# A change to a kernel

A Trainium2 kernel in raw Bass. Each change is traced through the code before it is run; then its result is given, and at the end why.

## The inputs

From the reference program:

~~~python
D_MODEL = 1024
BATCH = 1
SEQ = 256
DEPTH = 1
MIX_WIDTH = D_MODEL
HEAD_DIM = 64
SWA_Q_HEADS = 8
SWA_KV_HEADS = 2
SWA_GROUP = SWA_Q_HEADS // SWA_KV_HEADS
WINDOW = 128
BLOCK = 128
DIFF_HEADS = 4
DIFF_VDIM = 2 * HEAD_DIM
Q_BLOCK = 128
SWA_Q_COLS = SWA_Q_HEADS * HEAD_DIM
SWA_KV_COLS = SWA_KV_HEADS * HEAD_DIM
DIFF_QK_COLS = DIFF_HEADS * 2 * HEAD_DIM
DIFF_V_COLS = DIFF_HEADS * DIFF_VDIM
IN_COLS = SWA_Q_COLS + 2 * SWA_KV_COLS + 2 * DIFF_QK_COLS + DIFF_V_COLS
SWA_OUT = SWA_Q_HEADS * HEAD_DIM
DIFF_OUT = DIFF_HEADS * DIFF_VDIM
MEM_LEN = 256
CROSS_HEADS = 4
CROSS_HEAD_DIM = D_MODEL // CROSS_HEADS
D_FF = 4 * D_MODEL
ROPE_THETA = 10000.0
NORM_EPS = 1e-5
DEPTH_2 = 2
D_FF_2 = 2816
N_EVEN = (DEPTH_2 + 1) // 2
N_ODD = DEPTH_2 // 2
N_ADA = 9
EPS = 1e-6
NEG_INF = -1e30
CONV_WIDTH = 512
CONV_GROUPS = 8
CONV_TAPS = 3
MLA_HEADS = 8
MLA_NOPE = 64
MLA_ROPE = 32
MLA_V = 64
Q_LORA = 256
KV_LORA = 128
HY_IN = 3 * CONV_WIDTH + Q_LORA + KV_LORA + MLA_ROPE
def setup_inputs(seed=0):
    out = dict(first_inputs(seed))
    for name, value in second_inputs(seed + 1).items():
        if name != "x":
            out[name + "_2"] = value
    return out
def setup_inputs(seed=0):
    import zlib
    import numpy as np
    out = dict(_drawn_inputs(seed))
    spreads = {}
    factors = {'g_mix': 3.006,
     'sinks': 7.919,
     'lambda_q1': 3.711,
     'lambda_k2': 8.0,
     'g_diff': 4.324,
     'g_cross': 8.0,
     'g_mem': 8.0,
     'g_mlp': 3.185,
     'g_final': 2.747,
     'norm_g_2': 5.022,
     'final_g_2': 8.43,
     'hy_q_norm_2': 60.353,
     'hy_kv_norm_2': 64.0,
     'nsa_cmp_pe_2': 57.976,
     'nsa_gate_b_2': 64.0,
     'nsa_cmp_w1_2': 3.115}
    for name, (base, spread) in spreads.items():
        noise = np.random.default_rng([zlib.crc32(name.encode()), seed]).standard_normal(out[name].shape)
        drawn = base * np.exp(spread * noise) if base else spread * noise
        out[name] = __import__('jax').numpy.asarray(drawn.astype(out[name].dtype))
    for name, factor in factors.items():
        out[name] = (out[name] * factor).astype(out[name].dtype)
    return out
~~~

## The kernel

This version passes the check below. Parts that the changes do not touch are left out, as marked.

~~~python
import itertools
import math
from contextlib import ExitStack
import numpy as np
import concourse.bass as bass
from concourse import mybir
F32 = mybir.dt.float32
F32R = mybir.dt.float32r
I32 = mybir.dt.int32
ALU = mybir.AluOpType
ACT = mybir.ActivationFunctionType
AX = mybir.AxisListType
P = 128
S = 256
NT = S // P
D = 1024
KC = D // P
# ... lines 18 to 23 left out
RING = 3
# ... lines 25 to 38 left out
NC = (S - 32) // 16 + 1
G_MIX, G_CROSS, G_MEM, G_MLP, NORM_G, C_COL, Q_NORM, KV_NORM, CONV_W = 0, 8, 16, 24, 32, 80, 88, 90, 91
G_DIFF = CONV_W + 12
N_PRM = G_DIFF + 1
class Turns:
    def __init__(self):
        self.who = []
# ... lines 46 to 56 left out
class Plan:
    def __init__(self, A):
        self.A = A
        self.T, self.U = Turns(), Turns()
# ... lines 61 to 67 left out
        self.stages = []
# ... lines 69 to 77 left out
        self.n_squares = {"A": 0, "D": 0}
# ... lines 79 to 100 left out
        self.slots.append(dict(n=WIDE if self.wide else RING, zc=self.zc_left))
        return len(self.units) - 1
    def tick(self, done, upto=None, most=1):
        self.ticks.append((done, upto, most, []))
        return self.ticks[-1][3]
# ... lines 106 to 123 left out
    def stage(self, kind, **kw):
        kw["kind"] = kind
        self.stages.append(kw)
        return kw
    def rounds(self, n, who):
        return [self.T.add(w) for w in (who if isinstance(who, (list, tuple)) else [who] * n)]
    def nested(self, plan):
        outer, self.stages = self.stages, []
        plan()
        inner, self.stages = self.stages, outer
        return [("stage", st) for st in inner]
    def linear(self, w, K, N, dst, name, chunk0=0, side=None, tables=False, flush=None, lhs="a",
# ... lines 136 to 143 left out
        for c0, w_, to in blocks:
# ... lines 145 to 148 left out
            for k0 in range(0, kcs, per):
# ... lines 150 to 157 left out
                splits = self.tick(u - 1) if new and not (head and n_unit == 0) else []
# ... lines 159 to 181 left out
        return dict(w=wv, gate=gate, k0=k0, banks=[2 * ((last + 1 + nb) % 2) for nb in range(2)],
                    taken=[last - 1 + nb for nb in range(2)])
# ... lines 184 to 192 left out
    def out_rest(self, o):
# ... lines 194 to 201 left out
        splits = self.tick(us[0] - 1, us[1] + 2, 2)
        low = dict(splits=splits, skip=1)
        host = self.stage("out_rest", us=us, banks=o["banks"], acc0=acc0, ev=ev, k0=k0, left=self.left[k0:k0 + 4], first=o["splits"],
                          splits=splits)
        return dict(acc0=acc0, low=low, host=host, banks=[[o["banks"][nb] + tt for nb in range(2)] for tt in range(NT)], gate=o["gate"])
    def edge(self, acc, scale=None, shift=None, eps=1e-6, mod=None, rescale=False, last=False):
        st = dict(acc=acc, scale=scale, shift=shift, eps=eps, mod=mod, last=last)
# ... lines 209 to 211 left out
        kinds = [("g", 1e-5), ("x", eps)] if rescale else [("x", eps)]
        for key, e in kinds:
            st[key] = dict(n=self.norms, eps=e, squares=[[0, 0], [0, 0]])
# ... lines 215 to 222 stand in the diff
        for tt, h in itertools.product(range(NT), range(2)):
            for key in ("added", "gained") if rescale else ("added",):
                self.x_ready += acc is not None
                st[key][tt][h] = self.x_ready
# ... lines 227 to 233 left out
        for who in "AD":
# ... lines 235 to 244 left out
        st["first"] = self.tick(0, 0) if acc is None else []
        st["late"], st["b"] = self.tick(a - 2 if a else 0, a + 2), a + 1
        st["low"] = (acc or {}).get("low")
        st["turns"] = [self.rounds(2, ["D", "A"])]
        self.edge_open = self.stage("edge", **st)
# ... lines 250 to 256 stand in the diff
        st = dict(n=n, src=src, width=width, scale=scale, shift=shift, chunk0=chunk0, eps=eps, to=to,
                  turn=len(self.T.who), need=self.last_fill)
        for who in "AD":
            self.n_squares[who] += 1
        self.n_rstd += 2
        st.update(squares=dict(self.n_squares), rstd=[self.n_rstd - 1, self.n_rstd])
# ... lines 263 to 265 left out
        for who in "AD":
# ... lines 267 to 269 left out
    def norm_turn(self, st, col0=0, width=None, **to):
        st = dict(st, col0=col0, width=width or st["width"], lo0=self.norm_rounds, hi0=self.n_hi, **to)
# ... lines 272 to 289 left out
        return self.stage(kind, rounds=r, after=self.last_fill, **kw)
# ... lines 291 to 347 left out
    def mlp(self, kind, w_up, w_down, n, hb, gate, name):
# ... lines 349 to 376 left out
        for j in range(n):
# ... lines 378 to 404 left out
            if 0 < j < n - 1:
                for i, nk in enumerate(downs):
# ... lines 407 to 409 left out
                    e.append(("down", dict(k0=k0, base=last_base, nk=nk, u=u, t=t_last, tts=(0, 1),
                                            splits=self.tick(u - 1, None, 1 + (j == 2)),
# ... lines 412 to 420 left out
        self.stage("mlp", mlp=kind, steps=steps, n=n, hb=hb, name=name, acc0=acc0, left=list(self.left),
                   r0=self.r_done - NT * n)
        return dict(acc0=acc0, low=low, host=host, banks=[[2 * tt + nb for nb in range(2)] for tt in range(NT)],
                    gate=gate and (self.n_gates, gate[2]))
    def mlp_tail(self, j, down_unit, downs, t_last, fills, last_base, base, hid_turn):
        e, low, host = [], dict(splits=None, skip=0), {}
        def down(u, i, t, base, tts, free, final=False, nbs=(0, 1), **kw):
            e.append(("down", dict(dict(k0=sum(downs[:i]), base=base, nk=downs[i], u=u, t=t, tts=tts, free=free,
                                        splits=[], final=final, nbs=nbs), **kw)))
# ... lines 430 to 457 left out
        for tt in range(NT):
# ... lines 459 to 464 left out
        self.used[us[0]] = ("acc", self.acc_done - 2)
        self.used[us[1]] = ("acc", self.acc_done)
        return e, low, host
def make_plan(A):
    p = Plan(A)
# ... lines 470 to 476 stand in the diff
        mem.append(p.norm_stats("mem", D, ("prm", G_MEM), eps=1e-5))
# ... lines 478 to 489 left out
    def attend(which, turned, w, gate, nest, k0=0, late=None):
# ... lines 491 to 513 left out
    late = {}
# ... lines 515 to 519 left out
        late[4] = p.keys_turned
# ... lines 521 to 530 left out
    acc = p.out_rest(out[0])
    p.wide, p.zc_left = True, (p.groups[-1]["fill"], 0)
    p.edge(acc, ("prm", G_MLP), eps=1e-5)
    acc = p.mlp("relu2", A["w_up"][0], A["w_down"][0], N1, HB1, None, "mlp")
    for layer in range(2):
        p.edge(acc, ("mod", 0), (layer, 0), mod=(layer, 0), rescale=layer == 0)
        acc = p.mlp("swiglu", A["ff_w13_2"][layer, 0], A["ff_w2_2"][layer, 0], N2, HB2, (layer, 2, 0.5), f"ff{layer}0")
# ... lines 538 to 584 left out
            def rows():
                p.turned("w_nsa", 1, ["A"])
                turned.extend(p.keys_turned)
                p.stage("cmp_rows", after=p.last_fill, keys=turned[0])
# ... lines 589 to 628 left out
        acc = p.mlp("swiglu", A["ff_w13_2"][layer, 1], A["ff_w2_2"][layer, 1], N2, HB2, (layer, 8, 0.5), f"ff{layer}1")
    p.edge(acc, eps=1e-6, last=True)
# ... lines 631 to 648 left out
    first = len(p.groups)
# ... lines 650 to 676 left out
def build(nc, A, out):
    p = make_plan(A)
    ctx = ExitStack()
    with ctx:
        def sb(name, shape, dt=F32):
            return ctx.enter_context(nc.sbuf_tensor(name, [P] + shape, dt))
        def sem(name):
            return ctx.enter_context(nc.semaphore(name))
# ... lines 685 to 691 left out
        xn = sb("xn", [NT, D])
        aT = sb("aT", [KC, S], F32R)
        aTl = sb("aTl", [KC, S], F32R)
        with nc.sbuf_tensor("zc", [P, NT, 2048], F32) as zc:
# ... lines 696 to 701 left out
        kz = sb("kz", [12, S])
# ... lines 703 to 707 left out
        prm_rows, ab_rows, pe_rows = prow[:, 0, :], prow[:, 1:3, :], prow[:, 3, :]
        asum = prow[:, :, :].rearrange("p a b -> p (a b)")
        ident = sb("ident", [P])
# ... lines 711 to 718 left out
        prm = sb("prm", [N_PRM])
# ... lines 720 to 722 left out
        cact = sb("cact", [KC])
# ... lines 724 to 738 left out
        ss = sb("ss", [p.norms, NT, 2])
        ms = sb("ms", [2, NT])
        rstd = sb("rstd", [p.norms, NT])
        mhalf = sb("mhalf", [8])
# ... lines 743 to 753 left out
        kcz = sb("kcz", [2, 2 * NC])
# ... lines 755 to 763 left out
        def tbank(n):
            return ps[:, 6 + n % 2, :]
        def sbank(g):
            return ps[:, 2 * (g % 2):2 * (g % 2) + 2, :].rearrange("p a b -> p (a b)")
        w_raw = [sem(f"w_raw{i}") for i in range(RING)]
        w_hi, w_lo, w_used, acc_done = sem("w_hi"), sem("w_lo"), sem("w_used"), sem("acc_done")
        w_half = sem("w_half")
        ada_loaded, ada_sum = [sem(f"ada_loaded{i}") for i in range(2)], sem("ada_sum")
        ada_mid, ada_red, quad_set = sem("ada_terms"), sem("ada_blocks_summed"), sem("quad_set")
        t_ready, t_act, t_dve = sem("t_ready"), sem("t_act"), sem("t_dve")
        u_ready, u_act, u_dve = sem("u_ready"), sem("u_act"), sem("u_dve")
# ... lines 775 to 780 stand in the diff
        ss_act, ss_dve, rstd_ready = sem("ss_act"), sem("ss_dve"), sem("rstd_ready")
        root_ready, back_ready = sem("root_ready"), sem("back_root_ready")
        xn_act, xn_dve, xt_ready = sem("xn_act"), sem("xn_dve"), sem("turned_scaled")
        xg_ready, out_act, out_dve = sem("xg_ready"), sem("out_act"), sem("out_dve")
        nhi_ready, nlo_ready = sem("norm_hi_ready"), sem("norm_lo_ready")
        x_ready = sem("x_ready")
        z_roped, v_done, g_done = sem("z_roped"), sem("vector_steps"), sem("pool_steps")
        s_ready, s_taken, m_ready = sem("scores_ready"), sem("scores_taken"), sem("max_ready")
        p_ready, p_mixed, o_stored = sem("probs_ready"), sem("probs_mixed"), sem("o_stored")
        r_ready = sem("act_part_ready")
        dn_ss, dn_r, dn_done = sem("diff_ss"), sem("diff_rstd"), sem("diff_normed")
# ... lines 792 to 797 left out
        T, U = p.T, p.U
        first_stage = p.stages[0]
# ... lines 800 to 802 left out
        def wait_emptied(eng, turns, n, j=0):
            n_ = n(j if isinstance(j, int) else 2)
            for who, s in (("A", t_act if turns is T else u_act), ("D", t_dve if turns is T else u_dve)):
                if who in turns.who[n_]:
                    eng.wait_ge(s, at(j, lambda j: turns.emptied(who, n(j))))
# ... lines 808 to 925 left out
        def words(u):
            _, a, b, _ = p.units[u]
            return a * b
        def hi_of(u):
            slot = p.slots[u]["slot"]
            return (whi[:, slot, :] if slot < RING else wide[:, 0, :])[:, 0:words(u)]
        def lo_of(u):
            slot = p.slots[u]["slot"]
            return (wlo[:, slot, :] if slot < RING else wide[:, 1, :])[:, 0:words(u)]
        def raw_of(u):
            return raw[:, u % RING, 0:words(u)]
# ... lines 937 to 945 left out
        def split_hi(act, units):
            for u in units:
                wait_hi(act, u)
                act.activation(hi_of(u), raw_of(u), ACT.Copy).then_inc(w_hi, 1)
        def split_hi_half(act, units, i, first=None):
            for u in units:
                n = words(u) // 2
                c = slice(n * i, n * i + n)
                if i == 0:
                    wait_hi(act, u)
                ins = act.activation(hi_of(u)[:, c], raw_of(u)[:, c], ACT.Copy)
                if i:
                    ins.then_inc(w_hi, 1)
                elif first is not None:
                    ins.then_inc(first, 1)
        def split_lo(dve, units):
            for u in units:
                dve.wait_ge(w_hi, u + 1)
# ... lines 964 to 970 stand in the diff
            for tt in range(NT):
                sy.dma_start(x[:, tt], A["x"][0, tt * P:(tt + 1) * P, :]).then_inc(x_loaded[tt], 16)
# ... lines 973 to 978 stand in the diff
                dst = raw[:, slot, 0:a * b].rearrange("p (a b) -> p a b", a=a)
                ap = src(None)
                if len(ap.shape) == 4:
                    dst = dst.rearrange("p a (s f) -> p a s f", s=2)
                    for s in range(2):
                        sy.dma_start(dst[:, :, s, :], ap[:, :, s, :]).then_inc(w_raw[slot], 16)
                else:
                    sy.dma_start(dst, ap).then_inc(w_raw[slot], 16)
            for tt in range(NT):
                for h in range(2):
                    if (tt, h) == (1, 0):
                        sy.wait_ge(out_dve, 1)
# ... lines 991 to 995 left out
        def _(pe):
# ... lines 997 to 1000 left out
            def turn(t, items, rows=P):
                wait_free(pe, T, lambda j: t)
                for k, (src, col, kp) in enumerate(items):
                    m = src.shape[-1]
                    last = pe.transpose(tbank(t)[0:m, col:col + kp], src, ident[0:kp, 0:kp])
                last.then_inc(t_ready, 1)
            def use(u, j=0):
                pe.wait_ge(w_lo, at(j, lambda j: u(j) + 1))
            def warm(n):
                for _ in range(n):
# ... lines 1011 to 1022 stand in the diff
                def some(r, tt):
                    for k in range(min(2, nch - 2 * r)):
                        last = pe.transpose(tbank(st["rounds"][r])[:, k * S + tt * P:k * S + (tt + 1) * P],
                                            dst[:, tt, (c0 + 2 * r + k) * P:(c0 + 2 * r + k + 1) * P], ident[:, :])
                    return last
                pe.wait_ge(xn_act, st["xn"]["A"])
                early = range(min(2, len(st["rounds"])))
                for r in early:
                    wait_free(pe, T, lambda j: st["rounds"][r])
                    some(r, 0)
                pe.wait_ge(xn_dve, st["xn"]["D"])
                for r, t in enumerate(st["rounds"]):
                    if r not in early:
                        wait_free(pe, T, lambda j: t)
                        some(r, 0)
                    some(r, 1).then_inc(t_ready, 1)
            def edge_turns(st, tt):
                for q, (t, who, s) in enumerate(zip(st["turns"][tt], "DA", (xn_dve, xn_act))):
                    pe.wait_ge(s, st["xn"][who][tt])
# ... lines 1042 to 1052 stand in the diff
                kind, n = st["left"][k]
                if kind == "edge":
                    pe.wait_ge(nlo_ready, n + 3 * tt)
                elif kind == "tile":
                    wait_emptied(pe, T, lambda j: n[tt])
# ... lines 1058 to 1065 left out
            def linear(st):
# ... lines 1067 to 1069 left out
                for b, (n0, w, parts, fills, to, post) in enumerate(st["blocks"]):
# ... lines 1071 to 1073 left out
                    for i, tt in order:
                        part = parts[i]
                        u, k0, per, end = part["u"], part["k0"], part["per"], part["end"]
# ... lines 1077 to 1083 stand in the diff
                        if to == "conv":
                            for c in range(2):
                                cols = slice((2 * tt + c) * P, (2 * tt + c + 1) * P)
# ... lines 1087 to 1092 left out
                        else:
                            for k in range(per):
                                if post and (i, tt, k) == (1, 0, 2):
# ... lines 1096 to 1101 stand in the diff
                                             lo[:, kc, tt * P:(tt + 1) * P], wv[:, k], wl[:, k],
                                             i == 0 and k == 0, end and k == per - 1)
# ... lines 1104 to 1127 left out
            def mlp(st):
                hb = st["hb"]
                def body(j):
                    for what, e, get in events(st, j):
# ... lines 1132 to 1157 left out
                        elif what == "down":
# ... lines 1159 to 1161 left out
                            first, final = j == 1 and e["k0"] == 0, e["final"]
# ... lines 1163 to 1180 left out
                        elif what == "stage":
                            handle(e)
                run_steps(pe, st, body)
# ... lines 1184 to 1189 stand in the diff
                elif kind == "o_T":
                    if st["ready"] == "nsa":
# ... lines 1192 to 1355 left out
            def cmp_out(st):
                kv = st["kv"]
                for t in st["rounds"]:
# ... lines 1359 to 1366 left out
                    last.then_inc(t_ready, 1)
            def gate(st):
                pe.wait_ge(t_dve, T.emptied("D", st["last"]))
                turn(st["t"], [(mod[:, st["layer"], 8 * st["m"]:8 * st["m"] + 8], 0, P)])
            table = dict(params=params, edge=edge, edge_post=edge_post, gate=gate, norm_turn=norm_turn, linear=linear, mlp=mlp, qk1=turns_of, qk_cross=turns_of,
                         q_mla=turns_of, k_mla=turns_of, q_nsa=turns_of, k_nsa=turns_of, w_nsa=turns_of,
                         o_T=turns_of, attend=attend, attend_head=attend, out_first=out_first, out_rest=out_rest, cmp_hid=cmp_hid, cmp_turn=cmp_turn, cmp_out=cmp_out)
            for st in p.stages:
# ... lines 1375 to 1384 stand in the diff
            rows(pr, Q_NORM, 2, A["hy_q_norm_2"][0].rearrange("(a b) -> a b", b=P))
# ... lines 1386 to 1394 stand in the diff
                    src = half(x, tt, h)
                    if st["rescale"] and key == "x":
                        src = gained(tt, h)
                        act.wait_ge(x_ready, st["gained"][tt][h])
                    else:
                        wait_half(act, st, tt, h)
                    act.activation(square_dst(key, st, tt, h), src, ACT.Square, scale=1 / 32,
                                   accum_out=ss[:, e["n"], tt, h:h + 1]).then_inc(ss_act, 1)
# ... lines 1403 to 1406 left out
            def edge_scale(st, tt):
                n = st["x"]["n"]
                act.wait_ge(root_ready, st["root"][tt])
                src = gained(tt, 1) if st["rescale"] else half(x, tt, 1)
                act.activation(half(xn, tt, 1), src, ACT.Copy, scale=rstd[:, n, tt:tt + 1]).then_inc(xn_act, 1)
            def edge_chunk(st, to, c, src):
                scale, shift = edge_args(st, c)
                if shift is None:
                    return act.activation(to, src, ACT.Copy, scale=scale)
                return act.activation(to, src, ACT.Identity, bias=shift, scale=scale)
            def edge_high(c0, n, tt):
# ... lines 1418 to 1424 stand in the diff
                def first_chunk():
                    act.wait_ge(t_ready, t1 + 1)
                    if st["lo0"] + 3 * tt > 0:
                        act.wait_ge(nlo_ready, st["lo0"] + 3 * tt)
# ... lines 1429 to 1441 stand in the diff
                edge_high(4, 4, tt)
            def edge(st):
                late, b = st.get("late", []), st.get("b")
                if st["last"]:
                    for tt in range(NT):
                        edge_squares(st, "x", tt)
                    for tt, h in ((0, 0), (0, 1), (1, 1)):
                        act.wait_ge(root_ready, st["root"][tt])
                        act.wait_ge(xg_ready, 2 * tt + h + 1)
# ... lines 1451 to 1465 stand in the diff
                edge_all_squares(st, 1)
                split_hi_half(act, [u for u in late if u > b], 0)
            def edge_post(st):
                late, b = st["edge"]["late"], st["edge"]["b"]
                edge_scale(st["edge"], 1)
# ... lines 1471 to 1476 stand in the diff
                act.activation(trig[:, :, :, :], ang[:, :, :, :], ACT.Sin).then_inc(trig_ready, 1)
                for to, src in ((ident_r[:, :], ident[:, :]), (causal_r[:, :], causal[:, P:S]), (band_r[:, :], band[:, :])):
# ... lines 1479 to 1481 left out
            def norm_stats(st):
                n, src, dst = st["n"], src_of(st), norm_dst(st)
                wait_src(act, st, 0)
                if st["turn"] > 2:
                    act.wait_ge(t_ready, st["turn"])
                act.activation(dst[:, 0, :], src[:, 0, :], ACT.Square, accum_out=ss[:, n, 0, 0:1]).then_inc(ss_act, 1)
            def norm_rows(st):
                n, src, dst = st["n"], src_of(st), norm_dst(st)
# ... lines 1490 to 1520 left out
            def linear(st):
                for n0, w, parts, fills, to, post in st["blocks"]:
                    if post:
                        handle(post)
                    for part in parts:
# ... lines 1526 to 1528 left out
                        for tt in range(NT if part["end"] else 0):
# ... lines 1530 to 1534 left out
                            if to == "conv":
                                c = n0 // P + 2 * tt
                                dst, bank = zcf[:, c:c + 2, :], bank.rearrange("p (a b) -> p a b", b=S)
                            elif to == "zc":
                                dst = zc[:, tt, n0:n0 + w]
# ... lines 1540 to 1689 left out
        def _(dve):
# ... lines 1691 to 1694 left out
                ins.then_inc(v_done, 1)
                return steps[0]
# ... lines 1697 to 1705 stand in the diff
                acc = st["acc"]
                if acc["gate"]:
                    n, factor = acc["gate"]
                    dve.wait_ge(acc_done, acc["acc0"] + 2 * tt + nb + 1)
# ... lines 1710 to 1712 left out
            def edge_sum(st, tt, nb):
                acc, xs = st["acc"], half(x, tt, nb)
# ... lines 1715 to 1739 left out
            def edge_low(st, k, c0, n, tt):
                hi, lo = [t[:, c0:c0 + n, tt * P:(tt + 1) * P] for t in (aT, aTl)]
                dve.wait_ge(nhi_ready, st["hi0"] + 3 * tt + k + 1)
                dve.tensor_tensor(lo, tmp[:, c0 // 4, (c0 % 4) * P:(c0 % 4 + n) * P].rearrange("p (a b) -> p a b", b=P),
                                  hi.bitcast(F32), ALU.subtract).then_inc(nlo_ready, 1)
            def edge_q0(st, tt):
                t = st["turns"][tt][0]
                dve.wait_ge(t_ready, t + 1)
                if st["lo0"] + 3 * tt > 0:
                    dve.wait_ge(nlo_ready, st["lo0"] + 3 * tt)
                for c in range(4):
                    scale, shift = edge_args(st, c)
                    args = (scale, None, ALU.mult) if shift is None else (scale, shift, ALU.mult, ALU.add)
                    ins = dve.tensor_scalar(tmp[:, 0, c * P:(c + 1) * P], tbank(t)[:, c * P:(c + 1) * P], *args)
# ... lines 1754 to 1759 stand in the diff
                for tt in range(NT):
                    for h in range(2):
# ... lines 1762 to 1764 left out
                dve.wait_ge(root_ready, st["root"][1])
                dve.wait_ge(xg_ready, 3)
                dve.tensor_scalar(half(xn, 1, 0), half(z, 1, 0), rstd[:, st["x"]["n"], 1:2], None, ALU.mult).then_inc(out_dve, 1)
# ... lines 1768 to 1771 left out
            def edge(st):
# ... lines 1773 to 1775 left out
                if st["mod"]:
                    layer, k = st["mod"]
                    dve.wait_ge(t_dve, T.emptied("D", st["mod_last"]))
                    g0 = NORM_G + 8 * (3 * layer + k)
# ... lines 1780 to 1788 stand in the diff
                    return
                low, ahead = st["low"]["splits"][st["low"]["skip"]:], st["low"].get("ahead")
# ... lines 1791 to 1816 left out
            def split_lo_part(u, i, half=None):
# ... lines 1818 to 1821 left out
                else:
                    dve.wait_ge(w_hi, u + 1)
                ins = dve.tensor_tensor(lo_of(u)[:, c], raw_of(u)[:, c], hi_of(u)[:, c].bitcast(F32), ALU.subtract)
                if i:
                    ins.then_inc(w_lo, 1)
                else:
                    step(ins)
            def edge_post(st):
                edge = st["edge"]
                late, b = edge["late"], edge["b"]
# ... lines 1832 to 1837 stand in the diff
                        edge_rescale(edge, tt)
            def tables():
                dve.wait_ge(small_loaded, 16 * N_SMALL)
# ... lines 1841 to 1848 left out
            def norm_stats(st):
                n, src, dst = st["n"], src_of(st), norm_dst(st)
# ... lines 1851 to 1853 left out
                dve.scalar_tensor_tensor(dst[:, 1, :], src[:, 1, :], 1.0, src[:, 1, :], ALU.mult, ALU.mult,
                                         accum_out=ss[:, n, 1, 0:1]).then_inc(ss_dve, 1)
            def norm_rows(st):
                n, src, dst = st["n"], src_of(st), norm_dst(st)
# ... lines 1858 to 1916 left out
            def ada_terms(m):
# ... lines 1918 to 1920 left out
                for q in range(m["q0"], m["q0"] + 2):
# ... lines 1922 to 1926 left out
                    else:
                        before = araw[(q - 1) // 4][:, (q - 1) % 4, :]
                        dve.wait_ge(ada_mid, (KC - 1) * n + q)
                        ins = dve.scalar_tensor_tensor(asum if q == KC - 1 else w, w, c, before, ALU.mult, ALU.add)
# ... lines 1931 to 1938 left out
            def ada_out(m):
# ... lines 1940 to 1943 left out
                for q in range(4):
                    to = slice(32 * q, 32 * q + 32)
                    ins = dve.tensor_tensor(mod[to, m["layer"], c:c + 8], tbank(m["t"])[to, q:32:4],
# ... lines 1947 to 1976 left out
            def mlp(st):
                nk = st["hb"] // P
                def body(j):
                    for what, e, get in events(st, j):
# ... lines 1981 to 1991 left out
                        elif what == "up" and e["k0"] + e["cs"][-1] == KC - 1:
                            for tt in e["tts"]:
                                dve.wait_ge(r_ready, st["r0"] + NT * j + tt + 1)
                                bank = ubank(e["fills"][tt])
                                if st["mlp"] == "relu2":
                                    ins = dve.scalar_tensor_tensor(hid(tt), bank, 0.0, part(tt), ALU.max, ALU.mult)
                                else:
                                    ins = dve.tensor_tensor(hid(tt)[:, 0:HB2], bank[:, HB2:2 * HB2],
# ... lines 2000 to 2020 left out
            def o_T(st):
                for r, t in enumerate(st["rounds"]):
# ... lines 2023 to 2025 left out
                    if st["ready"] == "diff":
                        dve.wait_ge(gdiff_ready, 1)
                        ins = dve.scalar_tensor_tensor(aTl[to], bank, gdiff[:, 0:1], aT[to].bitcast(F32), ALU.mult, ALU.subtract)
# ... lines 2029 to 2066 left out
            def after(g):
# ... lines 2068 to 2081 left out
                if kind == "diff":
# ... lines 2083 to 2085 left out
                    for i in range(2):
# ... lines 2087 to 2089 left out
                        ins = dve.scalar_tensor_tensor(p0, p0, rinv[:, b, 2 * i:2 * i + 1], p1, ALU.mult, ALU.add)
# ... lines 2091 to 2252 left out
        def _(pool):
            def small(dst, src):
                pool.dma_start(dst, src).then_inc(small_loaded, 16)
            n_set = [0]
            def const(ins, wait=False):
                n_set[0] += 1
                ins.then_inc(consts_set, 1)
                if wait:
                    pool.wait_ge(consts_set, n_set[0])
# ... lines 2262 to 2270 left out
            const(pool.affine_select(out=band[:, P:S], in_=band[:, P:S], compare_op=ALU.is_ge, fill=NEG, base=0,
                                     pattern=[[-1, P]], channel_multiplier=1))
            const(pool.affine_select(out=band[:, 0:P], in_=band[:, 0:P], compare_op=ALU.is_gt, fill=NEG, base=0,
                                     pattern=[[1, P]], channel_multiplier=-1))
            for tt in range(NT):
# ... lines 2276 to 2284 stand in the diff
                ins.then_inc(g_done, 1)
                pool.wait_ge(g_done, n_steps[0])
            def root(st, tt):
                e = st["x"]
                m = ms[:, 0, tt:tt + 1]
                if st["rescale"]:
                    g, v = st["g"], ms[:, 1, tt:tt + 1]
                    pool.wait_ge(ss_act, g["squares"][tt][1])
                    g_step(pool.tensor_scalar(v, ss[:, g["n"], tt, 0:1], ss[:, g["n"], tt, 1:2], g["eps"], ALU.add, ALU.add))
                    g_step(pool.tensor_scalar(m, v, e["eps"], ss[:, e["n"], tt, 0:1], ALU.mult, ALU.add))
                pool.wait_ge(ss_act, e["squares"][tt][1])
                other = m if st["rescale"] else ss[:, e["n"], tt, 0:1]
                g_step(pool.tensor_scalar(ms[:, 0, tt:tt + 1], ss[:, e["n"], tt, 1:2], other, 0.0 if st["rescale"] else e["eps"],
                                          ALU.add, ALU.add))
# ... lines 2299 to 2318 stand in the diff
                pool.affine_select(out=quad[:, :].rearrange("p (a b) -> p a b", b=32), in_=quad[:, :].rearrange("p (a b) -> p a b", b=32),
                                   compare_op=ALU.not_equal, fill=1.0, base=-32 * q, pattern=[[0, 4], [-1, 32]],
                                   channel_multiplier=1).then_inc(quad_set, 1)
            def rms(st):
                n = st["n"]
                for tt, (who, squares) in enumerate((("A", ss_act), ("D", ss_dve))):
                    pool.wait_ge(squares, st["squares"][who])
# ... lines 2326 to 2414 left out
    A = {name: nc.dram_tensor("in_" + name, a.shape, mybir.dt.from_np(a.dtype), kind="ExternalInput").ap()
         for name, a in arrays.items()}
# ... lines 2417 to 2420 left out
~~~

## The check

Each version is built for the chip and then run in the instruction-level simulator with its race detector on. The run must end, and the outputs must be finite and agree with the reference within bounds. A version can fail by a data race, a semaphore race, a deadlock, NaN or inf, wrong values, a read of memory that it has not written, or a refusal by the build. The simulator fills memory that was never written with NaN and refuses most reads of bytes that still belong to an earlier tile.

## Change 1, to the kernel above

~~~diff
--- before.py
+++ after.py
@@ -215,8 +215,9 @@
             self.norms += 1
         for tt, h in itertools.product(range(NT), range(2)):
             for key in ("g", "x") if rescale else ("x",):
-                self.n_squares["A"] += 1
-                st[key]["squares"][tt][h] = self.n_squares["A"]
+                who = "A" if acc or tt == 0 else "D"
+                self.n_squares[who] += who == "A" or h == 0
+                st[key]["squares"][tt][h] = self.n_squares[who]
         st["root"] = [self.n_root + 1 + tt for tt in range(NT)]
         self.n_root += NT
         st["added"], st["gained"] = [[0, 0], [0, 0]], [[0, 0], [0, 0]]
@@ -250,7 +251,8 @@
     def edge_post(self, b):
         st, self.edge_open = self.edge_open, None
         st["turns"].append(self.rounds(2, ["D", "A"]))
-        return dict(kind="edge_post", edge=st, splits=self.tick(b - 2, b + 1))
+        params = self.rounds(2, "D") if st["acc"] is None else None
+        return dict(kind="edge_post", edge=st, splits=self.tick(b - 2, b + 1), params=params)
     def norm_stats(self, src, width, scale, shift=None, chunk0=0, eps=1e-6, to="a"):
         n = self.norms
         self.norms += 1
@@ -470,7 +472,7 @@
     p.ada_todo = [(layer, b) for layer in range(2) for b in range(ADA_N)]
     p.ada_every = (5, 5)
     p.ada_until(12)
-    p.stage("params", rounds=p.rounds(2, "D"))
+    p.stage("params", rounds=p.rounds(1, "D"))
     p.edge(None, ("prm", G_MIX), eps=1e-5)
     mem = []
     def mem_stats():
@@ -775,6 +777,8 @@
         x_loaded = [sem(f"x_loaded{i}") for i in range(NT)]
         mem_loaded, small_loaded = sem("mem_loaded"), sem("small_loaded")
         prm_loaded, gain_loaded = sem("prm_loaded"), sem("gain_loaded")
+        gmix_loaded, hi_first, lo_first = sem("gmix_loaded"), sem("first_hi_half"), sem("first_lo_half")
+        table_ready = sem("square_table_ready")
         consts_set = sem("consts_set")
         cact_ready, trig_ready, ang_ready = sem("cact_ready"), sem("trig_ready"), sem("ang_ready")
         lam_sums, lam_exps = sem("lam_sums"), sem("lam_exps")
@@ -964,7 +968,7 @@
                 dve.tensor_tensor(lo_of(u), raw_of(u), hi_of(u).bitcast(F32), ALU.subtract).then_inc(w_lo, 1)
         araw = [t.rearrange("p a b -> p (a b)").rearrange("p (a b) -> p a b", b=ADA_W)
                 for t in (qT[:, :, :], pT[:, :, :, :].rearrange("p a b c -> p (a b) c"))]
-        N_PRM_DMA, N_SMALL, N_CONST = 13, 14, 14
+        N_PRM_DMA, N_SMALL, N_CONST = 12, 14, 14
         block = ctx.enter_context(nc.Block())
         @block.sync
         def _(sy):
@@ -973,6 +977,9 @@
             for u, (src, a, b, _) in enumerate(p.units):
                 slot = u % RING
                 if u == RING:
+                    sy.dma_start(pe_rows[0:32, :], A["nsa_cmp_pe_2"][0].rearrange("v (c q) d -> (v c) (q d)", q=2)).then_inc(prm_loaded, 16)
+                    for l in range(2):
+                        sy.dma_start(ab_rows[0:72, l, :], A["ada_b_2"][l].rearrange("(a b) -> a b", b=P)).then_inc(prm_loaded, 16)
                     sy.dma_start(zc[:, :, 0:D], A["mem"][0].rearrange("(t p) d -> p t d", p=P)).then_inc(mem_loaded, 16)
                 if u >= RING:
                     sy.wait_ge(w_lo, u - RING + 1)
@@ -1011,12 +1018,14 @@
                     pe.matmul(ps[:, 0, 0:P], ident[:, :], ident[:, :], start=True, stop=True)
             def params(st):
                 pe.wait_ge(consts_set, 2)
-                warm(20)
+                pe.wait_ge(gmix_loaded, 16)
+                turn(st["rounds"][0], [(prm_rows[G_MIX:G_MIX + 8, :], 0, 8)])
+                warm(8)
+            def params_rest(rounds):
                 pe.wait_ge(prm_loaded, 16 * N_PRM_DMA)
-                pe.wait_ge(consts_set, N_CONST)
-                turn(st["rounds"][0], [(prm_rows[0:N_PRM, :], 0, N_PRM)])
-                turn(st["rounds"][1], [(ab_rows[0:72, 0, :], 0, 72), (ab_rows[0:72, 1, :], 72, 72),
-                                       (pe_rows[0:32, :], 144, 32)])
+                turn(rounds[0], [(prm_rows[0:N_PRM, :], 0, N_PRM)])
+                turn(rounds[1], [(ab_rows[0:72, 0, :], 0, 72), (ab_rows[0:72, 1, :], 72, 72),
+                                 (pe_rows[0:32, :], 144, 32)])
             def norm_turn(st):
                 n, nch, c0 = st["n"], st["width"] // P, st["col0"]
                 dst = norm_dst(st)
@@ -1042,11 +1051,12 @@
                     turn(t, [(xn[:, tt, (4 * q + c) * P:(4 * q + c + 1) * P], c * P, P) for c in range(4)])
             def edge(st):
                 if st["acc"] is None:
-                    warm(4)
                     edge_turns(st, 0)
-                    warm(6)
+                    warm(8)
             def edge_post(st):
                 edge_turns(st["edge"], 1)
+                if st["params"]:
+                    params_rest(st["params"])
             def wait_left(st, k, tt):
                 if k and st["left"][k] == st["left"][k - 1]:
                     return
@@ -1077,7 +1087,9 @@
                         cols = slice(part["off"], part["off"] + w)
                         wv, wl = [t.rearrange("p (a b) -> p a b", a=per)[:, :, cols] for t in (hi_of(u), lo_of(u))]
                         bank = ubank(fills[tt])
-                        if tt == 0:
+                        if u == 0 and tt == 0:
+                            pe.wait_ge(lo_first, 1)
+                        elif tt == 0:
                             use(lambda j: u)
                         if i == 0:
                             wait_free(pe, U, lambda j: fills[tt])
@@ -1096,6 +1108,8 @@
                                     handle(post)
                                 kc = c0 + k0 + k
                                 hi, lo = lhs[kc]
+                                if (u, tt, k) == (0, 0, 2):
+                                    use(lambda j: u)
                                 if b == 0:
                                     wait_left(st, k0 + k, tt)
                                 last = three(bank[:, 0:w], hi[:, kc, tt * P:(tt + 1) * P],
@@ -1184,6 +1198,7 @@
             def turns_of(st):
                 kind = st["kind"]
                 if kind == "qk1":
+                    pe.wait_ge(consts_set, N_CONST)
                     pe.wait_ge(z_roped, 2)
                 elif kind in ("q_mla", "k_mla"):
                     pe.wait_ge(packed, 1)
@@ -1375,10 +1390,13 @@
                 handle(st)
         @block.scalar
         def _(act):
-            def rows(dst, r0, n, src):
-                act.dma_start(dst[r0:r0 + n], src).then_inc(prm_loaded, 16)
+            def rows(dst, r0, n, src, loaded=prm_loaded):
+                act.dma_start(dst[r0:r0 + n], src).then_inc(loaded, 16)
             pr = prm_rows
-            for r0, name in ((G_MIX, "g_mix"), (G_CROSS, "g_cross"), (G_MEM, "g_mem"), (G_MLP, "g_mlp")):
+            rows(pr, G_MIX, 8, A["g_mix"][0].rearrange("(a b) -> a b", b=P), gmix_loaded)
+            act.wait_ge(consts_set, 2)
+            act.activation(xn[:, 0, 0:P], ident[:, :], ACT.Square).then_inc(table_ready, 1)
+            for r0, name in ((G_CROSS, "g_cross"), (G_MEM, "g_mem"), (G_MLP, "g_mlp")):
                 rows(pr, r0, 8, A[name][0].rearrange("(a b) -> a b", b=P))
             rows(pr, NORM_G, 48, A["norm_g_2"].rearrange("l i (a b) -> (l i a) b", b=P))
             rows(pr, C_COL, 8, A["c_2"][0].rearrange("(a b) -> a b", b=P))
@@ -1386,9 +1404,6 @@
             rows(pr, KV_NORM, 1, A["hy_kv_norm_2"])
             rows(pr, CONV_W, 12, A["hy_conv_w_2"][0].rearrange("k (a b) -> (k a) b", b=P))
             rows(pr, G_DIFF, 1, A["g_diff"])
-            act.dma_start(pe_rows[0:32, :], A["nsa_cmp_pe_2"][0].rearrange("v (c q) d -> (v c) (q d)", q=2)).then_inc(prm_loaded, 16)
-            for l in range(2):
-                act.dma_start(ab_rows[0:72, l, :], A["ada_b_2"][l].rearrange("(a b) -> a b", b=P)).then_inc(prm_loaded, 16)
             def edge_squares(st, key, tt, hs=(0, 1)):
                 e = st[key]
                 for h in hs:
@@ -1418,7 +1433,7 @@
                 act.activation(aT[:, c0:c0 + n, tt * P:(tt + 1) * P],
                                tmp[:, c0 // 4, (c0 % 4) * P:(c0 % 4 + n) * P].rearrange("p (a b) -> p a b", b=P),
                                ACT.Copy).then_inc(nhi_ready, 1)
-            def edge_columns(st, tt):
+            def edge_columns(st, tt, between=()):
                 t0, t1 = st["turns"][tt]
                 def chunk(c):
                     return edge_chunk(st, tmp[:, 1, c * P:(c + 1) * P], 4 + c, tbank(t1)[:, c * P:(c + 1) * P])
@@ -1429,13 +1444,19 @@
                     chunk(0)
                 if tt == 0:
                     first_chunk()
+                if between:
+                    between[0]()
                 act.wait_ge(xt_ready, st["xt0"] + tt + 1)
                 edge_high(0, 2, tt)
+                if between:
+                    between[1]()
                 if tt == 1:
                     first_chunk()
                 chunk(1)
                 wait_emptied(act, T, lambda j: t0)
                 edge_high(2, 2, tt)
+                if between:
+                    between[2]()
                 chunk(2)
                 chunk(3).then_inc(t_act, 1)
                 act.wait_ge(t_act, T.emptied("A", t1))
@@ -1451,15 +1472,14 @@
                         act.activation(half(xn, tt, h), half(z, tt, h), ACT.Copy,
                                        scale=rstd[:, st["x"]["n"], tt:tt + 1]).then_inc(out_act, 1)
                     return
+                if st["acc"] is None:
+                    act.wait_ge(table_ready, 1)
                 edge_all_squares(st, 0)
-                split_hi(act, st["first"])
                 edge_scale(st, 0)
                 if st["acc"] is None:
-                    edge_squares(st, "x", 1)
-                    split_hi(act, late)
-                    edge_columns(st, 0)
-                    act.wait_ge(t_dve, 1)
-                    act.activation(cact[:, :], prm[:, C_COL:C_COL + KC], ACT.Silu).then_inc(cact_ready, 1)
+                    edge_columns(st, 0, (lambda: split_hi_half(act, st["first"], 0, hi_first),
+                                         lambda: split_hi_half(act, st["first"], 1),
+                                         lambda: split_hi(act, late)))
                     return
                 split_hi(act, [u for u in late if u <= b])
                 edge_columns(st, 0)
@@ -1471,6 +1491,9 @@
                 if st["edge"]["acc"]:
                     split_hi_half(act, [u for u in late if u > b], 1)
                 edge_columns(st["edge"], 1)
+                if st["params"]:
+                    wait_emptied(act, T, lambda j: st["params"][0])
+                    act.activation(cact[:, :], prm[:, C_COL:C_COL + KC], ACT.Silu).then_inc(cact_ready, 1)
                 split_hi(act, st["splits"])
             def tables():
                 act.wait_ge(ang_ready, 1)
@@ -1697,9 +1720,13 @@
             def link(ins):
                 dve.wait_ge(v_done, step(ins))
             def params(st):
-                r0, r1 = st["rounds"]
+                r = st["rounds"][0]
+                dve.wait_ge(t_ready, r + 1)
+                dve.tensor_copy(prm[:, G_MIX:G_MIX + 8], tbank(r)[:, 0:8]).then_inc(t_dve, 1)
+            def params_rest(rounds):
+                r0, r1 = rounds
                 dve.wait_ge(t_ready, r0 + 1)
-                dve.tensor_copy(prm[:, :], tbank(r0)[:, 0:N_PRM]).then_inc(t_dve, 1)
+                dve.tensor_copy(prm[:, 8:N_PRM], tbank(r0)[:, 8:N_PRM]).then_inc(t_dve, 1)
                 dve.wait_ge(t_ready, r1 + 1)
                 dve.tensor_copy(prm2[:, :], tbank(r1)[:, 0:176]).then_inc(t_dve, 1)
             def edge_gate(st, tt, nb):
@@ -1754,6 +1781,11 @@
                     if c == 1:
                         ins.then_inc(xt_ready, 1)
                 ins.then_inc(t_dve, 1)
+                if st["acc"] is None and tt == 0:
+                    dve.wait_ge(hi_first, 1)
+                    u = st["first"][0]
+                    c = slice(0, words(u) // 2)
+                    dve.tensor_tensor(lo_of(u)[:, c], raw_of(u)[:, c], hi_of(u)[:, c].bitcast(F32), ALU.subtract).then_inc(lo_first, 1)
                 for k in range(2):
                     edge_low(st, k, 2 * k, 2, tt)
             def edge_last(st):
@@ -1780,9 +1812,12 @@
                     link(dve.scalar_tensor_tensor(msc[:, k, :], mod[:, layer, 8 * (3 * k + 1):8 * (3 * k + 2)], 1.0,
                                                   prm[:, g0:g0 + 8], ALU.add, ALU.mult))
                 if st["acc"] is None:
+                    params(first_stage)
+                    n = st["x"]["n"]
+                    dve.wait_ge(x_loaded[1], 16)
+                    dve.scalar_tensor_tensor(xn[:, 1, :], x[:, 1, :], 1 / D, x[:, 1, :], ALU.mult, ALU.mult,
+                                             accum_out=ss[:, n, 1, 0:1]).then_inc(ss_dve, 1)
                     edge_scale(st, 0)
-                    split_lo(dve, st["first"])
-                    params(first_stage)
                     edge_q0(st, 0)
                     split_lo(dve, st["late"])
                     edge_low(st, 2, 4, 4, 0)
@@ -1832,6 +1867,8 @@
                 edge_scale(edge, 1)
                 edge_q0(edge, 1)
                 edge_low(edge, 2, 4, 4, 1)
+                if st["params"]:
+                    params_rest(st["params"])
                 split_lo(dve, [u for u in late if u > b] + st["splits"])
                 if edge["rescale"]:
                     for tt in range(NT):
@@ -2276,9 +2313,6 @@
                 const(pool.affine_select(out=cmask[:, tt, :], in_=cmask[:, tt, :], compare_op=ALU.is_ge, fill=0.0,
                                          base=tt * P - 31, pattern=[[-16, NC]], channel_multiplier=1), tt == 1)
             const(pool.tensor_scalar(cneg[:, :, :], cmask[:, :, :], -1.0, -NEG, ALU.add, ALU.mult))
-            const(pool.memset(kz[:, :, :], 0.0))
-            const(pool.memset(kcz[:, :, :], 0.0), True)
-            assert n_set[0] == N_CONST
             n_steps = [0]
             def g_step(ins):
                 n_steps[0] += 1
@@ -2299,20 +2333,29 @@
                 pool.tensor_tensor(rstd[:, e["n"], tt:tt + 1], m, mhalf[:, 0:1], ALU.pow).then_inc(root_ready, 1)
                 if st["rescale"]:
                     pool.tensor_tensor(rstd[:, g["n"], tt:tt + 1], v, mhalf[:, 0:1], ALU.pow).then_inc(back_ready, 1)
+            root(p.stages[1], 0)
             for i in range(2):
                 for t in range(NT):
                     small(pos[:, i, t:t + 1], A["positions_2" if i else "positions"][0, t * P:(t + 1) * P].rearrange("(p a) -> p a", a=1))
-            root(p.stages[1], 0)
+            pool.wait_ge(ss_dve, p.stages[1]["x"]["squares"][1][1])
+            g_step(pool.tensor_scalar(ms[:, 0, 1:2], ss[:, p.stages[1]["x"]["n"], 1, 0:1], p.stages[1]["x"]["eps"], None, ALU.add))
+            pool.tensor_tensor(rstd[:, p.stages[1]["x"]["n"], 1:2], ms[:, 0, 1:2], mhalf[:, 0:1], ALU.pow).then_inc(root_ready, 1)
+            u = p.stages[1]["first"][0]
+            c = slice(words(u) // 2, words(u))
+            pool.wait_ge(w_hi, u + 1)
+            pool.tensor_tensor(lo_of(u)[:, c], raw_of(u)[:, c], hi_of(u)[:, c].bitcast(F32), ALU.subtract).then_inc(w_lo, 1)
             small(freq[:, :], A["rope_freq"].partition_broadcast(P))
             for i, name in enumerate(("lambda_q1", "lambda_k1", "lambda_q2", "lambda_k2")):
                 small(lamb[:, i, :], A[name][0].partition_broadcast(P))
-            root(p.stages[1], 1)
             small(sink[:, :], A["sinks"][0].partition_broadcast(P))
             small(gateb[:, :], A["nsa_gate_b_2"][0].partition_broadcast(P))
             for i in range(2):
                 small(w2s[:, 0, i * HD:(i + 1) * HD], A["nsa_cmp_w2_2"][0, 0])
             small(w2s[:, 1, 0:HD], A["nsa_cmp_w2_2"][0, 1])
             pool.dma_start(gbc[:, :], A["g_final"].partition_broadcast(P)).then_inc(gain_loaded, 16)
+            const(pool.memset(kz[:, :, :], 0.0))
+            const(pool.memset(kcz[:, :, :], 0.0))
+            assert n_set[0] == N_CONST
             pool.memset(quad[:, :], 0.0).then_inc(quad_set, 1)
             for q in range(4):
                 pool.wait_ge(quad_set, q + 1)
~~~

### Trace

1. Hunks in diff order.
- `edge` plan: first-edge tile 1 squares counted under "D", one count for both halves.
- `edge_post` plan: two "D" rounds of T added when `acc` is None. `make_plan`: the params stage falls from two rounds to one.
- New semaphores `gmix_loaded`, `hi_first`, `lo_first`, `table_ready`. `N_PRM_DMA` goes 13 to 12.
- Sync: `pe_rows` and `ab_rows` loads moved here at `u == RING`.
- PE: `params` turns 8 rows after `gmix_loaded`; `params_rest` is called in `edge_post`; warm counts change; `lo_first` guards unit 0, `use` moves to k = 2; `qk1` waits for `N_CONST`.
- ACT: `g_mix` has its own semaphore, dummy Square into `xn[:, 0, 0:P]`, unit 0 high split in halves inside `edge_columns`, `cact` moved to `edge_post`.
- DVE: `params` copies 8 columns, tile 1 squares by `scalar_tensor_tensor`, first low half of unit 0, `params_rest` in `edge_post`.
- Pool: `kz` and `kcz` memsets moved late, tile 1 root inlined, second low half of unit 0 written with `.then_inc(w_lo, 1)`.

2. Square counts. For tile 0, h = 0, 1: A = 1, 2. For tile 1: D += 1 at h = 0, += 0 at h = 1, so both entries are 1. DVE increments `ss_dve` once, Pool waits for 1. Later edges have a truthy `acc` and count A as before. Does anyone read the unwritten `ss[:, n, 1, 1:2]`? `root(p.stages[1], 1)` is gone and the inline form reads only `0:1`. The value is sum of x·(1/D)·x, equal to the earlier Square with scale 1/32. Closed.

3. Parameter DMAs. ACT rows on `prm_loaded`: g_cross, g_mem, g_mlp, norm_g, c, q_norm, kv_norm, conv_w, g_diff, which is 9. Sync adds 1 + 2 = 3. Total 12 = `N_PRM_DMA`, and the wait is for the full 192. Row group `G_MIX` is loaded under `gmix_loaded`, which PE waited for before. Closed.

4. Rounds of T. Params is turn 0 (bank 6), edge tile 0 is turn 1 (D, bank 7) and turn 2 (A, bank 6), tile 1 is 3 and 4, the rest 5 and 6. PE issues them in that order, since `params_rest` follows `edge_turns(st["edge"], 1)`. DVE and ACT consume in the same order.

5. Is `prm` complete when the scales are read? Formerly the D turn shared bank 6 with turn 0, so `t_ready` carried the copy's completion. Now turn 1 uses bank 7. On DVE the copy precedes `edge_scale(st, 0)`, whose increment of `xn_dve` PE waits for before turn 1. The Trainium skill, in its TensorE page, calls the DVE queue strict FIFO; the kernel also relies on a later increment covering an earlier instruction in `edge_q0`, where only c = 1 carries `xt_ready`. DVE then waits for `t_ready` 2. ACT waits for `t_ready` 3, whose turn 2 must wait for bank 6 to be emptied. Closed on these lines, `wait_free`'s body being left out.

6. `xn` as scratch. The dummy Square writes `xn[:, 0, 0:P]`, and `act.wait_ge(table_ready, 1)` stands before the real squares. DVE's product fills `xn[:, 1, :]`; ACT's scale of half 1 waits for `root_ready` 2, which Pool raises only after `ss_dve`. Closed.

7. Constants. Does the removed final wait expose Pool's read of `mhalf`? The `cmask` call with `tt == 1` still waits for every constant before it; the remaining ones are `cneg`, `kz`, `kcz`. The small DMAs are issued after that wait, so `small_loaded` covers `causal`, `band` and `ident`. PE now waits for all 14 at `qk1`. Whether another stage touches `kz` earlier is in left-out lines.

8. `cact` now comes after `wait_emptied(act, T, lambda j: st["params"][0])`, which covers the copy of columns 80 to 87. Its DVE consumer `ada_terms` is placed by left-out lines. `asum` aliases `prow`; DVE's `params_rest` waits for both transposes, so terms placed later on DVE are safe.

9. Progress in the first edge. PE turn 0 needs `gmix_loaded`; DVE copies; ACT and DVE scale after root 1; PE turns 1 and 2 run; ACT runs `first_chunk`, then the first high half, raising `hi_first`; DVE ends `edge_q0`, waits for `hi_first`, and raises `lo_first`. ACT waits for `xt_ready`, which DVE raised before waiting for `hi_first`. The second high half raises `w_hi` to 1 and frees Pool. No cycle.

10. Halves of unit 0. ACT writes words 0 to n/2, then the rest. DVE writes low words 0 to n/2, Pool the rest. PE waits for `lo_first`, then at `(u, tt, k) == (0, 0, 2)` runs `use(lambda j: u)`, that is `w_lo >= 1`. The operands are SBUF, legal for Pool.

11. Who increments `w_lo`? Before, every printed increment was on DVE, in unit order, so the value u + 1 meant units 0 to u were split. Now Pool increments for unit 0:
`pool.wait_ge(w_hi, u + 1)` then `pool.tensor_tensor(...).then_inc(w_lo, 1)`.
DVE no longer splits `st["first"]`, but runs `split_lo(dve, st["late"])` after `edge_q0`, each with `.then_inc(w_lo, 1)`. `late` is planned from unit 1, with `a + 2` as the upper bound.

12. Does anything put Pool's increment before DVE's? For unit 1 DVE waits for `w_hi >= 2`. ACT raises that in `between[2]`, right after `edge_high(2, 2, 0)`, needing raw data and `xt_ready`, nothing of Pool's low half. `edge_low` waits for `nhi_ready`, again ACT's. The only Pool value DVE awaited there is `root_ready` 1, raised before Pool's four small DMAs, its wait for `ss_dve` and its split. Even `root_ready` 2 precedes the Pool `tensor_tensor`. The line above DVE's subtraction in `split_lo` is the `w_hi` wait and holds nothing else.

13. Consequence with numbers. `w_lo` = 0; ACT reaches `w_hi` = 2; DVE may finish unit 1 and make `w_lo` = 1 while Pool still subtracts unit 0. PE's `w_lo >= 1` passes and reads `wl` chunks 2 onward of unit 0. Sync's `sy.wait_ge(w_lo, u - RING + 1)` for u = 3 is also 1, and its DMA then overwrites `raw` slot 0, which Pool is reading. The architecture page of the Trainium skill says engines run in parallel and are ordered only through semaphores, so Pool and DVE have no order here.

14. Could thresholds hide this? Waiting for the sum of both would be unambiguous, but threshold 1 can be met by either increment. `late` would have to be empty before these waits; that edge's ACT code passes it as the whole of `between[2]`, and `tick(0, 2)` offers units beyond 0. The code that fills the ticks is left out.

15. Weighing. Counts, banks, `prm` and the `xn` scratch close. The fault is `w_lo` with two unordered producers, and waits at 1 that either can satisfy. The first finding should be that semaphore ambiguity, ahead of the data race on `lo_of(0)` or `raw` that it permits. Wrong values need an unlucky schedule, so they rank lower. The unseen uses of `kz` and placement of `ada_terms` remain lesser risks.

Verdict before the run: it fails with a semaphore race (chance of passing: 10 in 100).

### Result

The version failed with a semaphore race.

~~~text
SemaphoreRace: SP (I-62) waits for semaphore $104 w_lo >= 1, which can be met by Pool (I-14098) (incremented it to 1) and also by DVE (I-11077) (incremented it to 2): on hardware the wait may pass after either.
~~~

## Trying a fix

Step 13 found it: SP's wait for w_lo >= 1 is met by Pool I-14098 or DVE I-11077, printed second. DVE's increment must follow Pool's. Likewise, DVE's half-split reads raw unit 0 outside w_lo's cover, so Pool must wait for lo_first.

~~~diff
--- before.py
+++ after.py
@@ -1820,4 +1820,5 @@
                     edge_scale(st, 0)
                     edge_q0(st, 0)
+                    dve.wait_ge(w_lo, 1)
                     split_lo(dve, st["late"])
                     edge_low(st, 2, 4, 4, 0)
@@ -2343,4 +2344,5 @@
             u = p.stages[1]["first"][0]
             c = slice(words(u) // 2, words(u))
+            pool.wait_ge(lo_first, 1)
             pool.wait_ge(w_hi, u + 1)
             pool.tensor_tensor(lo_of(u)[:, c], raw_of(u)[:, c], hi_of(u)[:, c].bitcast(F32), ALU.subtract).then_inc(w_lo, 1)
~~~

DVE's increments now follow Pool's, so count 1 means unit 0; Pool's wait for lo_first makes it mean both halves. No cycle appears: lo_first needs hi_first and root_ready 1, and Pool's split needs nothing after DVE's new wait. The remaining risk is a second fault in left-out lines, such as the later kz and kcz memsets or the placement of ada_terms. Chance of passing: 80 in 100.

The patched version passed the check.

The run confirms the two waits together, in the simulator and not on a chip. The patch cures the fault: `w_lo` at 1 now stands for both halves of unit 0. It gives up overlap, since Pool's half waits for DVE's and the split of `late` waits for Pool's. In place of Pool's wait, SP could wait for `lo_first` at u = 3, which would leave the halves free to overlap; that was not run. No run tested Pool's wait alone, so the need for it rests on the code.

## Why change 1 failed

The rule, that a wait must not be satisfiable by either of two unordered increments, comes from the message. In the original kernel, DVE alone incremented `w_lo` in the printed code and split `st["first"]` itself.

A chip could be harmed (not run): engines are ordered only through semaphores, so SP could overwrite `raw` slot 0 while Pool reads it, or PE could read the second half of `wlo` before it is written.

The trace in hindsight. The trace's verdict was right, and steps 11 to 13 decided it.

Step 9 has one false phrase, "DVE ends `edge_q0`, waits for `hi_first`": that wait is inside `edge_q0`, before its two `edge_low` calls. The conclusion of no cycle stands.

Steps 4, 5, 7, 8, 10, 11 and 14 lean partly on left-out lines: turns 3 and 4, `wait_free`, the setting of `mhalf`, `ada_terms`, `per`, and the contents of `late`. The patched version keeps the other hunks, so the doubts about `kz` and `ada_terms` raised no failure in the simulator. The data race of step 13 is absent from it, because a `w_lo` of 1 can come only from Pool. Step 13 names Pool as the reader of `raw` slot 0; DVE's first half reads it too, and Pool's wait for `lo_first` covers that read.

To carry over. When part of a split moves to another engine but keeps incrementing a counting semaphore, check that every threshold wait still counts fixed increments: list the producers and show that each increment the wait does not count is ordered after the counted ones or after the wait itself, or give the moved part its own semaphore and add its wait at each reader and at the buffer's refill.
